# A change to a kernel

A Trainium2 kernel in Tile for eight cores. Each change is traced through the code before it is run; then its result is given, and at the end why.

## The inputs

From the reference program:

~~~python
D_MODEL = 1024
BATCH = 1
SEQ = 512
DEPTH = 2
CTX_LEN = 256
GRID_W = 64
HEAD_DIM = 64
NA_HEADS = 8
NA_WIDTH = NA_HEADS * HEAD_DIM
NA_KH = 8
NA_KW = 16
LRU_WIDTH = D_MODEL // 2
LRU_BLOCKS = 8
LRU_BLOCK_DIM = LRU_WIDTH // LRU_BLOCKS
LRU_C = 8.0
CONV_W = 4
SWA_Q_HEADS = 8
SWA_KV_HEADS = 2
SWA_Q_WIDTH = SWA_Q_HEADS * HEAD_DIM
SWA_KV_WIDTH = SWA_KV_HEADS * HEAD_DIM
SWA_WINDOW = 128
SWA_BLOCK = 128
ROPE_BASE = 10000.0
D_FF = 4 * D_MODEL
NORM_EPS = 1e-6
MASK_VALUE = -1e30
IN_SIZES = (NA_WIDTH, NA_WIDTH, NA_WIDTH, LRU_WIDTH, LRU_WIDTH, SWA_Q_WIDTH, SWA_KV_WIDTH, SWA_KV_WIDTH, D_MODEL, D_MODEL, D_MODEL)
IN_SPLITS = tuple(sum(IN_SIZES[:i + 1]) for i in range(len(IN_SIZES) - 1))
IN_WIDTH = sum(IN_SIZES)
BRANCH_SIZES = (NA_WIDTH, LRU_WIDTH, SWA_Q_WIDTH)
BRANCH_SPLITS = (NA_WIDTH, NA_WIDTH + LRU_WIDTH)
MIX_WIDTH = sum(BRANCH_SIZES)
kernel_name = 'hybrid_natten_rglru_swa_prefix_dit'
_drawn_inputs = setup_float32
def setup_float32(seed: int = 0) -> dict:
    key = jax.random.key(0)
    ks = jax.random.split(key, 24)
    f32 = jnp.float32
    L = DEPTH
    def nrm(k, shape, s):
        return s * jax.random.normal(k, shape, f32)
    u = jax.random.uniform(ks[16], (L, 2, LRU_WIDTH), f32, 0.9, 0.999)
    a0 = u ** (1.0 / LRU_C)
    lru_lambda = jnp.log(a0) - jnp.log1p(-a0)
    return {
        'x': nrm(ks[0], (BATCH, SEQ, D_MODEL), 1.0),
        'c': nrm(ks[1], (BATCH, D_MODEL), 1.0),
        'ctx': nrm(ks[2], (BATCH, CTX_LEN, D_MODEL), 1.0),
        'c_ctx': nrm(ks[3], (D_MODEL,), 1.0),
        'w_mod': nrm(ks[4], (L, D_MODEL, 6 * D_MODEL), 0.5 * D_MODEL ** -0.5),
        'b_mod': nrm(ks[5], (L, 6 * D_MODEL), 0.02),
        'norm1_g': 1.0 + nrm(ks[6], (L, D_MODEL), 0.05),
        'norm2_g': 1.0 + nrm(ks[7], (L, D_MODEL), 0.05),
        'w_in': nrm(ks[8], (L, D_MODEL, IN_WIDTH), D_MODEL ** -0.5),
        'na_rpb': nrm(ks[9], (L, NA_HEADS, 2 * NA_KH - 1, 2 * NA_KW - 1), 0.1),
        'conv_w': nrm(ks[10], (L, CONV_W, LRU_WIDTH), CONV_W ** -0.5),
        'conv_b': nrm(ks[11], (L, LRU_WIDTH), 0.01),
        'lru_wa': nrm(ks[12], (L, 2, LRU_BLOCKS, LRU_BLOCK_DIM, LRU_BLOCK_DIM), LRU_BLOCK_DIM ** -0.5),
        'lru_ba': nrm(ks[13], (L, 2, LRU_WIDTH), 0.01),
        'lru_wx': nrm(ks[14], (L, 2, LRU_BLOCKS, LRU_BLOCK_DIM, LRU_BLOCK_DIM), LRU_BLOCK_DIM ** -0.5),
        'lru_bx': nrm(ks[15], (L, 2, LRU_WIDTH), 0.01),
        'lru_lambda': lru_lambda,
        'swa_sink': nrm(ks[17], (L, SWA_Q_HEADS), 0.5),
        'w_branch': nrm(ks[18], (L, MIX_WIDTH, D_MODEL), NA_WIDTH ** -0.5),
        'w_out': nrm(ks[19], (L, D_MODEL, D_MODEL), D_MODEL ** -0.5),
        'w_ff1': nrm(ks[20], (L, D_MODEL, D_FF), D_MODEL ** -0.5),
        'w_ff2': nrm(ks[21], (L, D_FF, D_MODEL), D_FF ** -0.5),
        'final_g': 1.0 + nrm(ks[22], (D_MODEL,), 0.05),
    }
def setup_float32(seed=0):
    import zlib
    import numpy as np
    out = dict(_drawn_inputs(seed))
    spreads = {}
    factors = {'na_rpb': 35.434, 'conv_b': 3.243, 'lru_ba': 64.0, 'lru_bx': 38.828, 'swa_sink': 64.0}
    for name, (base, spread) in spreads.items():
        noise = np.random.default_rng([zlib.crc32(name.encode()), seed]).standard_normal(out[name].shape)
        drawn = base * np.exp(spread * noise) if base else spread * noise
        out[name] = jnp.asarray(drawn.astype(out[name].dtype))
    for name, factor in factors.items():
        out[name] = (out[name] * factor).astype(out[name].dtype)
    return out
def setup_inputs():
    return {k: jnp.asarray(v).astype(jnp.bfloat16) for k, v in setup_float32(0).items()}
~~~

## The kernel

This version passes the check below. Parts that the changes do not touch are left out, as marked.

~~~python
import numpy as np
import ml_dtypes
import concourse.bass as bass
from concourse import mybir
AF = mybir.ActivationFunctionType
OP = mybir.AluOpType
BF = mybir.dt.bfloat16
F32 = mybir.dt.float32
PS = bass.MemoryType.PSUM
G8 = [list(range(8))]
RANKS = ("core_a", "core_b", "hbm")
NEG = -1e30
# ... lines 13 to 20 stand in the diff
        "lru_wa": (None, None, RANKS, None, None),
        "lru_ba": (None, None, RANKS),
        "lru_wx": (None, None, RANKS, None, None),
        "lru_bx": (None, None, RANKS),
        "lru_lambda": (None, None, RANKS),
        "swa_sink": (None, RANKS),
        "w_branch": (None, None, RANKS),
        "w_ff1": (None, None, RANKS),
        "w_ff2": (None, RANKS, None),
    }
def _tables():
# ... lines 32 to 40 left out
    for v, b in enumerate((0, 1, 3)):
        for p in range(128):
            qc = 16 * b + p // 8
            st = min(max(qc - 8, 0), 48)
# ... lines 45 to 52 left out
    row, col = (t // 64).astype(np.float32), (t % 64).astype(np.float32)
# ... lines 54 to 62 left out
def kernel(tc, ins, outs):
    nc = tc.nc
    V, A, P, T = nc.vector, nc.scalar, nc.gpsimd, nc.tensor
    tb_np, tf_np = _tables()
    tb_d = nc.inline_tensor(tb_np, name="tabs_b")
    tf_d = nc.inline_tensor(tf_np, name="tabs_f")
    import contextlib
# ... lines 70 to 112 stand in the diff
        def after(dmas, ins_):
            for d in dmas:
                tc.add_manual_dep(d.ins, ins_.ins.name, SYNC, reason="load after")
        pid = nc.sync.partition_id()
        kvo = nc.sync.snap((pid // 4) * 64)
        o64 = nc.sync.snap(pid * 64)
        o128 = nc.sync.snap(pid * 128)
        SRC = [(2560, o64, 64), (3072, kvo, 64), (0, o64, 64), (512, o64, 64), (1024, o64, 64), (3200, kvo, 64),
               (1536, o64, 64), (2048, o64, 64), (3328, o128, 128), (4352, o128, 128), (5376, o128, 128)]
        def load_win(l):
            win[l] = cp.tile([128, 8, 896], BF, name=f"win{l}", tag="win")
            w = ins["w_in"][l].rearrange("(k p) f -> p k f", p=128)
            col = [sum(n for _, _, n in SRC[:i]) for i in range(len(SRC))]
            ds = []
            for i in (6, 7, 0, 1, 2, 3, 4, 5, 8, 9, 10):
                base, off, n = SRC[i]
                ds.append(nc.sync.dma_start(out=win[l][:, :, col[i]:col[i] + n], in_=w[:, :, bass.ds(off + base, n)]))
            return ds
        def load_rest(l):
            wbr[l] = cp.tile([128, 3, 4, 128], BF, name=f"wbr{l}", tag="wbr")
            wout[l] = cp.tile([128, 8, 1024], BF, name=f"wout{l}", tag="wA")
            wf1[l] = cp.tile([128, 8, 512], BF, name=f"wf1{l}", tag="wf1")
            wf2[l] = cp.tile([128, 4, 1024], BF, name=f"wf2{l}", tag="wf2")
            ds = []
            dma = lambda **k: ds.append(nc.sync.dma_start(**k))
            dma(out=wbr[l][:], in_=ins["w_branch"][l].rearrange("(g p c) n -> p g c n", p=128, c=4))
            for i in range(4):
                dma(out=wout[l][:, 2 * i:2 * i + 2, :],
                                  in_=ins["w_out"][l].rearrange("(k p) f -> p k f", p=128)[:, 2 * i:2 * i + 2, :])
            for i in range(2):
                dma(out=wf1[l][:, 4 * i:4 * i + 4, :],
                                  in_=ins["w_ff1"][l].rearrange("(k p) f -> p k f", p=128)[:, 4 * i:4 * i + 4, :])
            for i in range(2):
                dma(out=wf2[l][:, 2 * i:2 * i + 2, :],
                                  in_=ins["w_ff2"][l].rearrange("(k p) f -> p k f", p=128)[:, 2 * i:2 * i + 2, :])
# ... lines 148 to 154 stand in the diff
            dma(out=rows2[8:10, 0:64], in_=ins["conv_b"][:])
            dma(out=rows2[8:10, 64:128], in_=ins["conv_b"][:])
            dma(out=rows2[10:12, :], in_=ins["lru_ba"].rearrange("l d c -> l (d c)"))
            dma(out=rows2[12:14, :], in_=ins["lru_bx"].rearrange("l d c -> l (d c)"))
            dma(out=rows2[14:16, :], in_=ins["lru_lambda"].rearrange("l d c -> l (d c)"))
            for i, nm in enumerate(("lru_wa", "lru_wx")):
                dma(out=wlru[:, i, :, :, :].rearrange("c l d e -> c (l d) e"), in_=ins[nm].rearrange("l d n c e -> c (l d n) e"))
# ... lines 162 to 167 stand in the diff
                    dma(out=raw[qr:128:8, l, :, :], in_=src)
        rows2 = cp.tile([40, 128], BF, name="rows2")
        V.memset(rows2[:], 0.0)
        sink_row = cp.tile([1, 2], BF, name="sink_row")
        padr = cp.tile([15, 2, 64], BF, name="padr")
        pad_d = nc.dram_tensor("pad_d", [15, 2, 64], BF)
        raw = cp.tile([128, 2, 8, 32], BF, name="raw")
        idb = tb[:, 0:128]
        idf = cp.tile([128, 128], F32, name="idf")
        V.tensor_copy(out=idf[:], in_=idb)
        ones = cp.tile([128, 128], BF, name="ones")
        V.memset(ones[:], 1.0)
        om = cp.tile([128, 1], BF, name="om")
# ... lines 181 to 200 stand in the diff
        NA_ = 8 * NT
        xT = {}
        for s in "cab":
            pt = ptt.tile([128, 8, NT], BF, name="xt", tag="ptt")
            for k in range(8):
                T.transpose(pt[:, k, :], xin[s][:, k * 128:(k + 1) * 128], idb[0:NT, 0:NT])
            xT[s] = cp.tile([128, 8, NT], F32, name=f"x0{s}", tag="x" + s, bufs=2)
            V.tensor_copy(out=xT[s][:], in_=pt[:])
        modf = [cp.tile([128, 6, 8, 2], F32, name=f"modf{l}") for l in range(2)]
# ... lines 210 to 228 stand in the diff
            V.tensor_scalar(out=gh[l][:], in0=modf[l][:, 2, :, :], scalar1=0.5, scalar2=None, op0=OP.mult)
        def norm(s, x, gain, shift, name, dt=BF):
# ... lines 231 to 252 stand in the diff
        WH = {"a": 0, "b": 0, "c": 1}
        def gather_h(s, h, name):
            n = NT
            H = wk.tile([128, 8, 8, n], BF, name=name, tag="big" + s, bufs=2)
            with tc.collective(replica_groups=G8, shared_outs=[H[:]], sems=1, stream="h" + s) as cc:
                cc.remote_dma_broadcast_einops(H[:].rearrange("p r k t -> p r (k t)"), h[:].rearrange("p k t -> p (k t)"),
# ... lines 259 to 265 stand in the diff
            for v, (j0, w) in enumerate(((8, 24), (0, 32), (0, 24))):
                P.tensor_tensor(out=nb[:, v, 256:256 + 8 * w].rearrange("p (j r) -> p r j", r=8), in0=raw[:, l, :, ::-1][:, :, j0:j0 + w],
                                in1=tb[:, 384 + 32 * v + j0:384 + 32 * v + j0 + w].unsqueeze(1).to_broadcast([128, 8, w]), op=OP.add)
            return nb
        late_ins = {}
        def late_consts():
            p2 = ptt.tile([128, 40], BF, name="p2", tag="ptt")
            T.transpose(p2[:], rows2[:], idb[0:40, 0:40])
            V.tensor_copy(out=prm2[:], in_=p2[:])
            lam = prm2[:, LAM:LAM + 2]
# ... lines 276 to 302 left out
        rot = {"S": 0, "M": 0, "N": 0, "C": 0}
        def copy_out(i, out, in_):
            if i % 2:
                V.tensor_copy(out=out, in_=in_)
            else:
                A.copy(out=out, in_=in_)
        def attend(kind, sink, pieces, masks, vchunks, y_out):
# ... lines 310 to 315 left out
            col = 0
            for pc, mk in zip(pieces, masks):
# ... lines 318 to 323 left out
                m = wk.tile([128, 1], F32, name="mx", bufs=6)
                init = mx[:] if mx is not None else (sink if sink is not None else 1e30)
                V.tensor_tensor_reduce(out=buf[:, col:col + n], in0=s[:, 0:n], in1=mk, scale=-1.0, scalar=init,
                                       op0=OP.add, op1=OP.min, accum_out=m[:])
                mx = m
                col += n
            w = col + (1 if sink is not None else 0)
            pr = wk.tile([128, 642], BF, name="pr", bufs=2)
            sm = wk.tile([128, 1], F32, name="sm", bufs=4)
# ... lines 333 to 339 stand in the diff
            ptb = wk.tile([128, 5, 128], BF, name="ptb", bufs=2)
            i = 0
            while i < len(vchunks):
                j = i
                while j < len(vchunks) and vchunks[j][1] == vchunks[i][1]:
                    j += 1
                kk = vchunks[i][1]
                copy_out(rot["N"] + rot["S"] + rot["M"] + i, ptb[0:kk, i:j, :], pt[0:kk, i:j, :])
                i = j
            for i, (o, kk, v) in enumerate(vchunks):
                T.matmul(y_out, v, ptb[0:kk, i, :], start=(i == 0), stop=(i == len(vchunks) - 1))
        STR = "cab"
        HALF = {"a": 0, "b": 1}
        OFF = {"c": 0, "a": 256, "b": 512}
        def start_layer(s, l):
            h = norm(s, xT[s], g1p[l][:, :, WH[s]], modf[l][:, 0, :, WH[s]], "h1" + s)
            return gather_h(s, h, "H" + s)
        H = {}
        hops = {}
# ... lines 359 to 380 stand in the diff
                    T.matmul(p[0:m, :], win[l][:, k, c0:c0 + m], H[s][:, :, k, :], start=(k == 0), stop=(k == 7))
                return p
            xpc = wk.tile([64, 259], BF, name="xpc")
            xpl = wk.tile([64, 515], BF, name="xpl")
            for xp, n in ((xpc, 256), (xpl, 512)):
                P.memset(xp[:, 0:2], 0.0)
                P.memset(xp[:, n + 2:n + 3], 0.0)
# ... lines 388 to 402 left out
            def conv_gates(xp, o, n):
                pu = acc((128, n))
                for i in range(4):
                    T.matmul(pu[:], dw[:, l, i, :, :].rearrange("p a b -> p (a b)"), xp[:, i:i + n], start=(i == 0), stop=(i == 3))
                op = A.activation(out=u[:, o:o + n], in_=pu[:], func=AF.Identity, bias=prm2[:, CB + l:CB + 1 + l])
                for i, dst in ((0, tr), (1, ti)):
                    pg = acc((128, n))
# ... lines 410 to 415 stand in the diff
                ls = slice(256 * h_, 256 * h_ + 256) if s != "c" else None
                p = proj(s, 384)
                A.copy(out=(xpc[:, 2:258] if s == "c" else xpl[:, 2 + 256 * h_:258 + 256 * h_]), in_=p[0:64, :])
                if need_q:
                    V.tensor_copy(out=gbx[:, OFF[s]:OFF[s] + 256], in_=p[64:128, :])
                if s == "c":
                    conv_gates(xpc, 0, 256)
                p = proj(s, 0)
# ... lines 424 to 448 left out
                if s == "c":
                    A.copy(out=vTc[:], in_=p[:])
                    pv = ptt.tile([128, 2, 128], BF, name="pv", tag="ptt")
                    for i in range(2):
                        T.transpose(pv[:, i, :], vTc[:, 128 * i:128 * i + 128], idb)
                    V.tensor_copy(out=vc[:], in_=pv[:])
                else:
                    V.tensor_copy(out=vT[0:64, :].rearrange("p (c r) -> p r c", r=8)[:, 4 * h_:4 * h_ + 4, :], in_=rm(p[0:64, :]))
                    A.copy(out=vT[64:128, ls], in_=p[64:128, :])
# ... lines 458 to 463 stand in the diff
            bb = wk.tile([128, 768], BF, name="bb")
            A.activation(out=Th[:], in_=tr[:], func=AF.Tanh, bias=hc[:, 0, l:l + 1], scale=hc[:, 0, l:l + 1])
            A.activation(out=E[:], in_=tr[:], func=AF.Exp, bias=hc[:, 2, l:l + 1], scale=hc[:, 2, l:l + 1])
            A.activation(out=av[:], in_=tr[:], func=AF.Exp, bias=hc[:, 1, l:l + 1], scale=hc[:, 1, l:l + 1])
            V.scalar_tensor_tensor(out=E[:], in0=E[:], scalar=1.0, in1=Th[:], op0=OP.add, op1=OP.mult)
            V.scalar_tensor_tensor(out=bb[:], in0=ti[:], scalar=1.0, in1=u[:], op0=OP.add, op1=OP.mult)
            A.activation(out=mu[:], in_=E[:], func=AF.Sqrt, scale=0.25)
            V.tensor_tensor(out=bb[:], in0=bb[:], in1=mu[:], op=OP.mult)
# ... lines 472 to 474 left out
            V.tensor_tensor_scan(out=hh[64:128, 767:255:-1], data0=av[64:128, 767:255:-1], data1=bb[64:128, 767:255:-1],
                                 initial=hh[64:128, 0:1], op0=OP.mult, op1=OP.add)
            f0 = 256 if last else 0
            gq = wk.tile([64, 768], F32, name="gq", tag="t3", bufs=5)
            gt = wk.tile([64, 768], BF, name="gt")
            A.activation(out=gq[:, f0:], in_=gbx[:, f0:], func=AF.Square)
            P.tensor_scalar(out=gq[:, f0:], in0=gq[:, f0:], scalar1=0.044715, scalar2=1.0, op0=OP.mult, op1=OP.add)
            P.tensor_tensor(out=gq[:, f0:], in0=gq[:, f0:], in1=gbx[:, f0:], op=OP.mult)
            A.activation(out=gt[:, f0:], in_=gq[:, f0:], func=AF.Tanh, scale=0.7978845608028654)
# ... lines 484 to 492 stand in the diff
            def send_y(s, g):
                with tc.collective(replica_groups=G8, shared_outs=[Y[s][g][:]], sems=1, stream=f"y{s}{g}") as cc:
                    cc.remote_dma_broadcast_einops(Y[s][g][:], yT[s][g][:], remote_sem=cc.sems[0],
                                                   repeat="R (p g) t -> S (R p) g t", sizes={"g": 4, "p": 16})
                    cc.wait_inc(cc.sems[0], 16, acquire=[Y[s][g][:]])
            for s in streams:
# ... lines 499 to 585 stand in the diff
                    for i in range(2):
                        attend("C", None if g == 0 else nsk, [[(q[:, 128 * i:128 * i + 128], k[:], 256)]], [m1[:, 0:256]],
# ... lines 588 to 593 stand in the diff
                T.transpose(vnp[0:w, b, :], vT[0:64, c0:c0 + w], idb[0:64, 0:64])
            V.tensor_copy(out=vna[:, 1:4, :], in_=vnp[:, 1:4, :])
            V.tensor_copy(out=vna[0:64, 0, :], in_=vnp[0:64, 0, :])
            V.tensor_copy(out=vna[0:64, 4, :], in_=vnp[0:64, 4, :])
            vsp = ptt.tile([128, 4, 64], BF, name="vsp", tag="ptt")
            vsw = wk.tile([128, 4, 64], BF, name="vsw")
            for b in range(4):
                T.transpose(vsp[:, b, :], vT[64:128, 128 * b:128 * b + 128], idb[64:128, 64:128])
            V.tensor_copy(out=vsw[:], in_=vsp[:])
            py = pyy.tile([64, 512], F32, name="py", tag="py")
# ... lines 604 to 614 left out
            def swa(n, yo):
# ... lines 616 to 620 left out
                for i, bl in enumerate(range(lo, hi)):
                    vch.append((256 + 128 * i, 128, vsw[:, bl, :]))
                if n == 0:
                    attend("S", nsk, [[cx, kb(0, 2)]], [m0[:]], vch, yo)
                elif n == 3:
# ... lines 626 to 635 stand in the diff
                    n = 2 * HALF[s] + i
# ... lines 637 to 654 stand in the diff
~~~

## The check

Each version is built for the chip and then run in the instruction-level simulator with its race detector on. The run must end, and the outputs must be finite and agree with the reference within bounds. A version can fail by a data race, a semaphore race, a deadlock, NaN or inf, wrong values, a read of memory that it has not written, or a refusal by the build. The simulator fills memory that was never written with NaN and refuses most reads of bytes that still belong to an earlier tile. Tile gives a tile its slot at its first write; tiles of one tag take their slots in the order in which the code first writes them, while other ready work may be reordered; a deadlock over slots is found when the kernel is built.

## Change 1, to the kernel above

~~~diff
--- before.py
+++ after.py
@@ -13,8 +13,9 @@
 def input_shard_spec():
     return {
         "ctx": (None, RANKS, None),
-        "w_mod": (None, None, RANKS),
-        "b_mod": (None, RANKS),
+        "c": (None, RANKS),
+        "c_ctx": (RANKS,),
+        "w_mod": (None, RANKS, None),
         "na_rpb": (None, RANKS, None, None),
         "conv_w": (None, None, RANKS),
         "conv_b": (None, RANKS),
@@ -70,43 +71,40 @@
     with contextlib.ExitStack() as es:
         cp = es.enter_context(tc.tile_pool(name="const", bufs=1))
         wk = es.enter_context(tc.tile_pool(name="work", bufs=1))
-        pa = es.enter_context(tc.tile_pool(name="pa", bufs=3, space=PS))
+        pa = es.enter_context(tc.tile_pool(name="pa", bufs=2, space=PS))
+        pch = es.enter_context(tc.tile_pool(name="pch", bufs=1, space=PS))
         pss = es.enter_context(tc.tile_pool(name="pss", bufs=2, space=PS))
         ptt = es.enter_context(tc.tile_pool(name="ptt", bufs=2, space=PS))
         pyy = es.enter_context(tc.tile_pool(name="pyy", bufs=1, space=PS))
+        chain = pch.tile([128, 512], F32, name="chain")
+        STAT = {"c": 256, "a": 320, "b": 384}
         def acc(shape=(128, 512), dt=F32):
             return pa.tile(list(shape), dt, name="acc", tag="acc")
+        r1 = lambda ap: ap.rearrange("(k p) -> k p", p=128)
+        cT = cp.tile([128, 2], BF, name="cT")
+        nc.sync.dma_start(out=cT[:, 0:1], in_=ins["c"][0].rearrange("(p o) -> p o", o=1))
+        nc.sync.dma_start(out=cT[:, 1:2], in_=ins["c_ctx"].rearrange("(p o) -> p o", o=1))
+        wmod = [cp.tile([128, 6144], BF, name=f"wmod{l}", tag="wmod") for l in range(1)] + [None]
+        def load_wmod(l, a, b):
+            if wmod[l] is None:
+                wmod[l] = cp.tile([128, 6144], BF, name=f"wmod{l}", tag="wmod")
+            return nc.sync.dma_start(out=wmod[l][:, a:b], in_=ins["w_mod"][l][:, a:b])
+        load_wmod(0, 0, 2048)
+        xin = {s: wk.tile([32, 1024], BF, name="xin" + s, tag="big" + s, bufs=2) for s in "cab"}
+        tb = cp.tile([128, 736], BF, name="tb")
+        rows = cp.tile([112, 128], BF, name="rows")
+        nc.scalar.dma_start(out=tb[:], in_=tb_d[:])
+        nc.sync.dma_start(out=xin["c"][:], in_=ins["ctx"][0])
+        nc.scalar.dma_start(out=rows[0:96, :], in_=ins["b_mod"].rearrange("l (j p) -> (l j) p", p=128))
+        nc.scalar.dma_start(out=rows[96:112, :], in_=ins["norm1_g"].rearrange("l (k p) -> (l k) p", p=128))
+        o32 = nc.sync.snap(nc.sync.partition_id() * 32)
+        nc.sync.dma_start(out=xin["a"][:], in_=ins["x"][0, bass.ds(o32, 32), :])
+        nc.sync.dma_start(out=xin["b"][:], in_=ins["x"][0, bass.ds(o32 + 256, 32), :])
         warm = cp.tile([1, 1], F32, name="warm")
         V.memset(warm[:], 0.0)
         A.activation(out=warm[:], in_=warm[:], func=AF.Tanh)
-        rows = cp.tile([96, 128], BF, name="rows")
-        V.memset(rows[:], 0.0)
-        r1 = lambda ap: ap.rearrange("(k p) -> k p", p=128)
-        nc.sync.dma_start(out=rows[0:8, :], in_=ins["c"][0].rearrange("(k p) -> k p", p=128))
-        nc.sync.dma_start(out=rows[8:16, :], in_=r1(ins["c_ctx"]))
-        xin = {s: wk.tile([32, 1024], BF, name="xin" + s, tag="big" + s, bufs=2) for s in "cab"}
-        tb = cp.tile([128, 736], BF, name="tb")
-        o32 = nc.scalar.snap(nc.scalar.partition_id() * 32)
-        nc.scalar.dma_start(out=xin["c"][:], in_=ins["ctx"][0])
-        nc.scalar.dma_start(out=tb[:], in_=tb_d[:])
-        nc.scalar.dma_start(out=xin["a"][:], in_=ins["x"][0, bass.ds(o32, 32), :])
-        nc.scalar.dma_start(out=xin["b"][:], in_=ins["x"][0, bass.ds(o32 + 256, 32), :])
-        wmod = [None, None]
-        def load_wmod(l, n=4):
-            wmod[l] = cp.tile([128, 8, 768], BF, name=f"wmod{l}", tag="wA")
-            ds = []
-            for i in range(n):
-                s = 8 // n
-                ds.append(nc.sync.dma_start(
-                    out=wmod[l][:, i * s:(i + 1) * s, :],
-                    in_=ins["w_mod"][l].rearrange("(k p) f -> p k f", p=128)[:, i * s:(i + 1) * s, :]))
-            return ds
-        load_wmod(0)
-        nc.scalar.dma_start(out=rows[68:80, :], in_=ins["b_mod"].rearrange("l (j p) -> (l j) p", p=128))
-        nc.scalar.dma_start(out=rows[16:32, :], in_=ins["norm1_g"].rearrange("l (k p) -> (l k) p", p=128))
         pad = cp.tile([15, 2, 64], BF, name="pad")
         V.memset(pad[:], 0.0)
-        nc.scalar.dma_start(out=pad[:, :, 16:47], in_=ins["na_rpb"].rearrange("l n r c -> r (l n) c"))
         win, wbr, wout, wf1, wf2 = [None] * 2, [None] * 2, [None] * 2, [None] * 2, [None] * 2
         wlru = cp.tile([64, 2, 2, 2, 64], BF, name="wlru")
         SYNC = mybir.DependencyInfo(mybir.DependencyClass.Sync, mybir.DependencyReason.DATA)
@@ -148,7 +146,7 @@
             return ds
         ld_win0 = load_win(0)
         tf = cp.tile([128, 1024], F32, name="tf")
-        late = [nc.sync.dma_start(out=tf[:], in_=tf_d[:])]
+        late = []
         def small_loads():
             dma = lambda **k: late.append(nc.sync.dma_start(**k))
             dma(out=rows2[0:8, 0:64], in_=ins["conv_w"].rearrange("l i c -> (l i) c"))
@@ -162,6 +160,8 @@
             dma(out=sink_row[:], in_=ins["swa_sink"].rearrange("l n -> n l"))
             dma(out=rows2[16:32, :], in_=ins["norm2_g"].rearrange("l (k p) -> (l k) p", p=128))
             dma(out=rows2[32:40, :], in_=r1(ins["final_g"]))
+        def raw_loads():
+            dma = lambda **k: late.append(nc.sync.dma_start(**k))
             for l in range(2):
                 for qr in range(8):
                     src = bass.AP(pad_d, ((7 - qr) * 2 + l) * 64 + 9, [[1, 16], [128, 8], [1, 32]])
@@ -181,20 +181,17 @@
         V.memset(om[:], 1.0 / 1024)
         mhalf = cp.tile([64, 1], F32, name="mhalf")
         P.memset(mhalf[:], -0.5)
-        p0 = ptt.tile([128, 16], BF, name="p0", tag="ptt")
-        T.transpose(p0[:], rows[0:16, :], idb[0:16, 0:16])
-        cT = cp.tile([128, 16], F32, name="cT")
-        V.tensor_copy(out=cT[:], in_=p0[:])
-        cth = cp.tile([128, 16], F32, name="cth")
+        cth = cp.tile([128, 2], F32, name="cth")
         A.activation(out=cth[:], in_=cT[:], func=AF.Tanh, scale=0.5)
-        c1 = cp.tile([128, 16], F32, name="c1")
-        V.scalar_tensor_tensor(out=c1[:], in0=cth[:], scalar=1.0, in1=cT[:], op0=OP.add, op1=OP.mult)
-        condT = cp.tile([128, 8, 2], BF, name="condT")
-        V.tensor_scalar(out=condT[:], in0=c1[:].rearrange("p (w k) -> p k w", w=2), scalar1=0.5, scalar2=None, op0=OP.mult)
-        p1 = ptt.tile([128, 96], BF, name="p1", tag="ptt")
-        T.transpose(p1[:], rows[:], idb[0:96, 0:96])
-        prm = cp.tile([128, 96], F32, name="prm")
-        V.tensor_copy(out=prm[:], in_=p1[:])
+        condT = cp.tile([128, 2], BF, name="condT")
+        V.scalar_tensor_tensor(out=condT[:], in0=cth[:], scalar=1.0, in1=cT[:], op0=OP.add, op1=OP.mult)
+        nc.scalar.dma_start(out=pad[:, :, 16:47], in_=ins["na_rpb"].rearrange("l n r c -> r (l n) c"))
+        p1 = ptt.tile([128, 112], BF, name="p1", tag="ptt")
+        T.transpose(p1[:], rows[:], idb[0:112, 0:112])
+        prm = cp.tile([128, 16], F32, name="prm")
+        b8 = cp.tile([128, 96], F32, name="b8")
+        V.tensor_scalar(out=b8[:], in0=p1[:, 0:96], scalar1=0.125, scalar2=None, op0=OP.mult)
+        V.tensor_copy(out=prm[:], in_=p1[:, 96:112])
         prm2 = cp.tile([128, 40], F32, name="prm2")
         NG2, FG, CW, CB, HB, LAM = 16, 32, 0, 8, 10, 14
         NT = 32
@@ -210,19 +207,23 @@
         g1p = [cp.tile([128, 8, 2], F32, name=f"g1p{l}") for l in range(2)]
         g2p = [cp.tile([128, 8, 2], F32, name=f"g2p{l}") for l in range(2)]
         gh = [cp.tile([128, 8, 2], F32, name=f"gh{l}") for l in range(2)]
-        def modulation(l):
-            pm = acc((128, 6, 2))
-            for j in range(6):
-                for k in range(8):
-                    T.matmul(pm[:, j, :], wmod[l][:, k, j * 128:(j + 1) * 128], condT[:, k, :], start=(k == 0), stop=(k == 7))
-            ms = cp.tile([128, 6, 2], F32, name=f"ms{l}")
-            V.tensor_tensor(out=ms[:], in0=pm[:], in1=prm[:, 68 + 6 * l:74 + 6 * l].unsqueeze(2).to_broadcast([128, 6, 2]), op=OP.add)
-            flat = modf[l][:].rearrange("p i k w -> p (i k w)").rearrange("p (r f) -> p r f", r=8)
-            with tc.collective(replica_groups=G8, shared_outs=[modf[l][:]], sems=1, stream="m") as cc:
-                cc.remote_dma_broadcast_einops(flat, ms[:].rearrange("p j w -> p (j w)"), remote_sem=cc.sems[0], repeat="R p f -> S p R f")
-                cc.wait_inc(cc.sems[0], 16, acquire=[modf[l][:]])
-            V.scalar_tensor_tensor(out=g1p[l][:], in0=modf[l][:, 1, :, :], scalar=1.0,
-                                   in1=prm[:, 16 + 8 * l:24 + 8 * l].unsqueeze(2).to_broadcast([128, 8, 2]), op0=OP.add, op1=OP.mult)
+        def modulation(l, i0, i1):
+            j0, n = 8 * i0, 8 * (i1 - i0)
+            pm = acc((128, 48, 2))
+            for j in range(n):
+                T.matmul(pm[:, j, :], wmod[l][:, (j0 + j) * 128:(j0 + j + 1) * 128], condT[:], start=True, stop=True)
+            ms = cp.tile([128, 48, 2], F32, name=f"ms{l}{i0}", tag="ms")
+            V.scalar_tensor_tensor(out=ms[:, 0:n, :], in0=pm[:, 0:n, :], scalar=0.5,
+                                   in1=b8[:, 48 * l + j0:48 * l + j0 + n].unsqueeze(2).to_broadcast([128, n, 2]), op0=OP.mult, op1=OP.add)
+            mall = cp.tile([128, 8, 2 * n], F32, name=f"mall{l}{i0}", tag="mall")
+            with tc.collective(replica_groups=G8, shared_outs=[mall[:]], sems=1, stream="m") as cc:
+                cc.remote_dma_broadcast_einops(mall[:], ms[:, 0:n, :].rearrange("p j w -> p (j w)"), remote_sem=cc.sems[0], repeat="R p f -> S p R f")
+                cc.wait_inc(cc.sems[0], 16, acquire=[mall[:]])
+            V.tensor_reduce(out=modf[l][:, i0:i1, :, :].rearrange("p i k w -> p (i k w)"), in_=mall[:].rearrange("p r f -> p f r"),
+                            axis=mybir.AxisListType.X, op=OP.add)
+            if i0 == 0:
+                V.scalar_tensor_tensor(out=g1p[l][:], in0=modf[l][:, 1, :, :], scalar=1.0,
+                                       in1=prm[:, 8 * l:8 + 8 * l].unsqueeze(2).to_broadcast([128, 8, 2]), op0=OP.add, op1=OP.mult)
         def modulation2(l):
             V.scalar_tensor_tensor(out=g2p[l][:], in0=modf[l][:, 4, :, :], scalar=1.0,
                                    in1=prm2[:, NG2 + 8 * l:NG2 + 8 + 8 * l].unsqueeze(2).to_broadcast([128, 8, 2]), op0=OP.add, op1=OP.mult)
@@ -231,22 +232,22 @@
             n = NT
             sq = wk.tile([128, 8, n], BF, name="sq" + s)
             A.activation(out=sq[:], in_=x[:], func=AF.Square)
-            st = acc((n, 1))
+            st = chain[0:n, STAT[s]:STAT[s] + 1]
             for k in range(8):
-                T.matmul(st[:], sq[:, k, :], om[:], start=(k == 0), stop=(k == 7))
+                T.matmul(st, sq[:, k, :], om[:], start=(k == 0), stop=(k == 7))
             ms = wk.tile([n, 1], F32, name="ms" + s)
-            V.tensor_scalar(out=ms[:], in0=st[:], scalar1=1e-6, scalar2=None, op0=OP.add)
+            V.tensor_scalar(out=ms[:], in0=st, scalar1=1e-6, scalar2=None, op0=OP.add)
             rs = wk.tile([n, 1], F32, name="rs" + s)
             P.tensor_tensor(out=rs[:], in0=ms[:], in1=mhalf[0:n, :], op=OP.pow)
-            bc = acc((128, n))
-            T.matmul(bc[:], rs[:].to_broadcast([n, 128]), idf[0:n, 0:n], start=True, stop=True)
+            bc = chain[:, STAT[s] + 32:STAT[s] + 64]
+            T.matmul(bc, rs[:].to_broadcast([n, 128]), idf[0:n, 0:n], start=True, stop=True)
             xg = wk.tile([128, 8, n], F32, name="xg" + s, tag="fx" + s)
             V.tensor_tensor(out=xg[:], in0=x[:], in1=gain.unsqueeze(2).to_broadcast([128, 8, n]), op=OP.mult)
             h = wk.tile([128, 8, n], dt, name=name, tag="h" + s)
             if shift is None:
-                V.tensor_tensor(out=h[:], in0=xg[:], in1=bc[:].unsqueeze(1).to_broadcast([128, 8, n]), op=OP.mult)
+                V.tensor_tensor(out=h[:], in0=xg[:], in1=bc.unsqueeze(1).to_broadcast([128, 8, n]), op=OP.mult)
                 return h
-            V.tensor_tensor(out=xg[:], in0=xg[:], in1=bc[:].unsqueeze(1).to_broadcast([128, 8, n]), op=OP.mult)
+            V.tensor_tensor(out=xg[:], in0=xg[:], in1=bc.unsqueeze(1).to_broadcast([128, 8, n]), op=OP.mult)
             hlast[0] = V.tensor_tensor(out=h[:], in0=xg[:], in1=shift.unsqueeze(2).to_broadcast([128, 8, n]), op=OP.add)
             return h
         hlast = [None]
@@ -259,7 +260,7 @@
                                                remote_sem=cc.sems[0], repeat="R p f -> S p R f")
                 cc.wait_inc(cc.sems[0], 16, acquire=[H[:]])
             return H
-        modulation(0)
+        modulation(0, 0, 2)
         def na_bias(l):
             nb = cp.tile([128, 3, 512], BF, name=f"nab{l}", tag="nab")
             P.memset(nb[:, :, 0:256], 0.0)
@@ -333,7 +334,10 @@
             A.activation(out=pr[:, 0:w], in_=buf[:, 0:w], func=AF.Exp, bias=mx[:], scale=-1.0, accum_out=sm[:])
             ri = wk.tile([128, 1], F32, name="ri", bufs=4)
             V.reciprocal(out=ri[:], in_=sm[:])
-            V.tensor_scalar(out=pr[:, 0:col], in0=pr[:, 0:col], scalar1=ri[:], scalar2=None, op0=OP.mult)
+            if sum(rot.values()) % 2:
+                P.tensor_tensor(out=pr[:, 0:col], in0=pr[:, 0:col], in1=ri[:].to_broadcast([128, col]), op=OP.mult)
+            else:
+                V.tensor_scalar(out=pr[:, 0:col], in0=pr[:, 0:col], scalar1=ri[:], scalar2=None, op0=OP.mult)
             pt = ptt.tile([128, 5, 128], BF, name="pt", tag="ptt")
             for i, (o, kk, _) in enumerate(vchunks):
                 T.transpose(pt[0:kk, i, :], pr[:, o:o + kk], idb)
@@ -359,22 +363,19 @@
         for s in STR:
             H[s] = start_layer(s, 0)
             hops[s] = hlast[0]
-        after(ld_win0[4:6], hops["c"])
-        after(ld_win0[6:8], hops["a"])
-        after(ld_win0[8:], hops["b"])
+        after(ld_win0[8:], hops["c"])
         V.tensor_copy(out=padr[:], in_=pad[:, :, ::-1])
         nc.sync.dma_start(out=pad_d[:], in_=padr[:])
+        nc.sync.dma_start(out=tf[:], in_=tf_d[:])
         small_loads()
         hc, hb, dw, nsink, m1, m0 = late_consts()
-        load_wmod(1)
-        modulation(1)
-        modulation2(0)
+        load_wmod(0, 2048, 6144)
+        ldr0 = load_rest(0)
+        raw_loads()
         cm_ = lambda t, h: t[:].rearrange("p (c r) -> p r c", r=8)[:, 4 * h:4 * h + 4, :]
         CH = [(0, 64), (64, 128), (192, 128), (320, 128), (448, 64)]
         for l in range(2):
             last = l == 1
-            if l == 0:
-                load_rest(0)
             def proj(s, c0, m=128):
                 p = acc((128, NA_))
                 for k in range(8):
@@ -410,6 +411,92 @@
                     T.matmul(pg[:], wlru[:, i, l, :, :].rearrange("p a b -> p (a b)"), u[0:64, o:o + n], start=True, stop=True)
                     A.activation(out=dst[:, o:o + n], in_=pg[:], func=AF.Tanh, bias=hb[:, 2 * i + l:2 * i + l + 1], scale=0.5)
                 return op
+            streams = "ab" if last else "cab"
+            yT = {s: [wk.tile([64, NA_], BF, name=f"y{g}{s}") for g in range(3)] for s in streams}
+            Y = {s: [wk.tile([128, 4, NA_], BF, name=f"Y{g}{s}") for g in range(3)] for s in streams}
+            tg, pr3, M, xn = {}, {}, {}, {}
+            def gates(s):
+                for g in (1, 0, 2):
+                    p = proj(s, 512 + 128 * g)
+                    tg[s, g] = wk.tile([128, NA_], BF, name=f"tg{g}{s}", tag="tg" + s, bufs=3)
+                    A.activation(out=tg[s, g][:], in_=p[:], func=AF.Tanh, scale=0.5)
+            def merge(s):
+                ts = []
+                for g in (1, 0, 2):
+                    p = acc((128, NA_))
+                    for c in range(4):
+                        T.matmul(p[:], wbr[l][:, g, c, :], Y[s][g][:, c, :], start=(c == 0), stop=(c == 3))
+                    t_ = wk.tile([128, NA_], BF, name=f"pb{g}{s}", tag="pb" + s, bufs=3)
+                    V.scalar_tensor_tensor(out=t_[:], in0=tg[s, g][:], scalar=1.0, in1=p[:], op0=OP.add, op1=OP.mult)
+                    ts.append(t_)
+                V.tensor_tensor(out=ts[0][:], in0=ts[0][:], in1=ts[1][:], op=OP.add)
+                V.tensor_tensor(out=ts[0][:], in0=ts[0][:], in1=ts[2][:], op=OP.add)
+                M[s] = wk.tile([128, 8, NT], BF, name="M" + s)
+                with tc.collective(replica_groups=G8, shared_outs=[M[s][:]], sems=1, stream="q" + s) as cc:
+                    cc.remote_dma_broadcast_einops(M[s][:], ts[0][:], remote_sem=cc.sems[0], rearrange="R p (S t) -> S p R t", sizes={"t": NT})
+                    cc.wait_inc(cc.sems[0], 16, acquire=[M[s][:]])
+            def residual(s, po, gate, x, name):
+                t2 = wk.tile([128, 8, NT], F32, name="t2" + s, tag="fx" + s)
+                V.tensor_tensor(out=t2[:], in0=po, in1=gate.unsqueeze(2).to_broadcast([128, 8, NT]), op=OP.mult)
+                out = cp.tile([128, 8, NT], F32, name=name, tag="x" + s, bufs=2)
+                V.tensor_tensor(out=out[:], in0=x[:], in1=t2[:], op=OP.add)
+                return out
+            def outproj(s):
+                po = chain[:, 0:256].rearrange("p (c t) -> p c t", c=8)
+                for c in range(8):
+                    for k in range(8):
+                        T.matmul(po[:, c, :], wout[l][:, k, 128 * c:128 * c + 128], M[s][:, k, :], start=(k == 0), stop=(k == 7))
+                xn[s] = residual(s, po, gh[l][:, :, WH[s]], xT[s], f"xa{l}{s}")
+                h = norm(s, xn[s], g2p[l][:, :, WH[s]], modf[l][:, 3, :, WH[s]], "h2" + s)
+                H[s] = gather_h(s, h, "G" + s)
+            rcv = {}
+            relu1 = []
+            def ffn(s):
+                act = []
+                for f in range(2):
+                    p = acc((128, 2, NA_))
+                    for e in range(2):
+                        for k in range(8):
+                            T.matmul(p[:, e, :], wf1[l][:, k, 256 * f + 128 * e:256 * f + 128 * e + 128], H[s][:, :, k, :], start=(k == 0), stop=(k == 7))
+                    rl = wk.tile([128, 2, NA_], BF, name="rl" + s, tag="rl", bufs=2)
+                    relu1.append(A.activation(out=rl[:], in_=p[:], func=AF.Relu))
+                    a_ = wk.tile([128, 2, NA_], BF, name=f"act{f}{s}", tag="act", bufs=4)
+                    V.tensor_tensor(out=a_[:], in0=rl[:], in1=rl[:], op=OP.mult)
+                    act.append(a_)
+                snd = wk.tile([128, 8, 8, NT], BF, name="snd" + s, tag="big" + s, bufs=2)
+                for c in range(0, 8, 2):
+                    p = acc((128, 2, NA_))
+                    for e in range(2):
+                        for f in range(4):
+                            T.matmul(p[:, e, :], wf2[l][:, f, 128 * (c + e):128 * (c + e) + 128], act[f // 2][:, f % 2, :], start=(f == 0), stop=(f == 3))
+                    copy_out(c // 2, snd[:, :, c:c + 2, :].rearrange("p r c t -> p c r t"), p[:].rearrange("p c (r t) -> p c r t", r=8))
+                rcv[s] = wk.tile([128, 8, 8, NT], BF, name="rcv" + s, tag="big" + s, bufs=2)
+                with tc.collective(replica_groups=G8, shared_outs=[rcv[s][:]], sems=1, stream="f" + s) as cc:
+                    cc.remote_dma_broadcast_einops(rcv[s][:].rearrange("p r c t -> p r (c t)"), snd[:].rearrange("p r c t -> p r (c t)"),
+                                                   remote_sem=cc.sems[0], rearrange="R p S f -> S p R f")
+                    cc.wait_inc(cc.sems[0], 16, acquire=[rcv[s][:]])
+            def ffn_sum(s):
+                po = chain[:, 0:256].rearrange("p (c t) -> p c t", c=8)
+                for r in range(8):
+                    T.matmul(chain[:, 0:256], idb, rcv[s][:, r, :, :].rearrange("p c t -> p (c t)"), start=(r == 0), stop=(r == 7))
+                xT[s] = residual(s, po, modf[l][:, 5, :, WH[s]], xn[s], f"xb{l}{s}")
+                if not last:
+                    H[s] = start_layer(s, 1)
+                else:
+                    output(s)
+            def output(s):
+                h = norm(s, xT[s], prm2[:, FG:FG + 8], None, "hf" + s)
+                pf = ptt.tile([NT, 8, 128], BF, name="pf", tag="ptt")
+                for k in range(8):
+                    T.transpose(pf[:, k, :], h[:, k, :], idb)
+                of = wk.tile([NT, 1024], BF, name="of" + s, tag="big" + s, bufs=2)
+                V.tensor_copy(out=of[:], in_=pf[:].rearrange("p k f -> p (k f)"))
+                oa = cp.tile([NT, 8, 1024], BF, name="oa" + s, tag="wA")
+                with tc.collective(replica_groups=G8, shared_outs=[oa[:]], sems=1, stream="o" + s) as cc:
+                    cc.remote_dma_broadcast_einops(oa[:], of[:], remote_sem=cc.sems[0], repeat="R p f -> S p R f")
+                    cc.wait_inc(cc.sems[0], 16, acquire=[oa[:]])
+                o = 256 * HALF[s]
+                nc.sync.dma_start(out=outs[0][0, o:o + 256, :].rearrange("(r p) f -> p r f", r=8), in_=oa[:])
             for s in STR:
                 need_q = s != "c" or not last
                 h_ = HALF.get(s)
@@ -458,6 +545,12 @@
             uop = conv_gates(xpl, 256, 512)
             if last:
                 after(load_rest(1), uop)
+            else:
+                gates("c")
+                modulation(0, 2, 6)
+                modulation2(0)
+                load_wmod(1, 0, 6144)
+                ldw1 = load_win(1)
             t3 = lambda nm: wk.tile([128, 768], F32, name=nm, tag="t3", bufs=5)
             E, Th, av = t3("E"), t3("Th"), t3("av")
             mu = wk.tile([128, 768], BF, name="mu")
@@ -484,9 +577,6 @@
             V.scalar_tensor_tensor(out=gt[:, f0:], in0=gt[:, f0:], scalar=1.0, in1=gbx[:, f0:], op0=OP.add, op1=OP.mult)
             hs = wk.tile([64, 768], F32, name="hs", tag="t3", bufs=5)
             V.tensor_tensor(out=hs[:, f0:], in0=hh[0:64, f0:], in1=hh[64:128, f0:], op=OP.add)
-            streams = "ab" if last else "cab"
-            yT = {s: [wk.tile([64, NA_], BF, name=f"y{g}{s}") for g in range(3)] for s in streams}
-            Y = {s: [wk.tile([128, 4, NA_], BF, name=f"Y{g}{s}") for g in range(3)] for s in streams}
             for s in streams:
                 V.scalar_tensor_tensor(out=yT[s][1][:], in0=hs[:, OFF[s]:OFF[s] + NA_], scalar=0.5,
                                        in1=gt[:, OFF[s]:OFF[s] + NA_], op0=OP.mult, op1=OP.mult)
@@ -499,87 +589,6 @@
                 send_y(s, 1)
             nab = na_bias(l)
             nsk = nsink[:, l:l + 1]
-            tg, pr3, M, xn = {}, {}, {}, {}
-            def gates(s):
-                for g in (1, 0, 2):
-                    p = proj(s, 512 + 128 * g)
-                    tg[s, g] = wk.tile([128, NA_], BF, name=f"tg{g}{s}", tag="tg" + s, bufs=4)
-                    A.activation(out=tg[s, g][:], in_=p[:], func=AF.Tanh, scale=0.5)
-            def merge(s):
-                ts = []
-                for g in (1, 0, 2):
-                    p = acc((128, NA_))
-                    for c in range(4):
-                        T.matmul(p[:], wbr[l][:, g, c, :], Y[s][g][:, c, :], start=(c == 0), stop=(c == 3))
-                    t_ = wk.tile([128, NA_], BF, name=f"pb{g}{s}", tag="pb" + s, bufs=3)
-                    V.scalar_tensor_tensor(out=t_[:], in0=tg[s, g][:], scalar=1.0, in1=p[:], op0=OP.add, op1=OP.mult)
-                    ts.append(t_)
-                V.tensor_tensor(out=ts[0][:], in0=ts[0][:], in1=ts[1][:], op=OP.add)
-                V.tensor_tensor(out=ts[0][:], in0=ts[0][:], in1=ts[2][:], op=OP.add)
-                M[s] = wk.tile([128, 8, NT], BF, name="M" + s)
-                with tc.collective(replica_groups=G8, shared_outs=[M[s][:]], sems=1, stream="q" + s) as cc:
-                    cc.remote_dma_broadcast_einops(M[s][:], ts[0][:], remote_sem=cc.sems[0], rearrange="R p (S t) -> S p R t", sizes={"t": NT})
-                    cc.wait_inc(cc.sems[0], 16, acquire=[M[s][:]])
-            def residual(s, po, gate, x, name):
-                t2 = wk.tile([128, 8, NT], F32, name="t2" + s, tag="fx" + s)
-                V.tensor_tensor(out=t2[:], in0=po[:], in1=gate.unsqueeze(2).to_broadcast([128, 8, NT]), op=OP.mult)
-                out = cp.tile([128, 8, NT], F32, name=name, tag="x" + s, bufs=2)
-                V.tensor_tensor(out=out[:], in0=x[:], in1=t2[:], op=OP.add)
-                return out
-            def outproj(s):
-                po = acc((128, 8, NT))
-                for c in range(8):
-                    for k in range(8):
-                        T.matmul(po[:, c, :], wout[l][:, k, 128 * c:128 * c + 128], M[s][:, k, :], start=(k == 0), stop=(k == 7))
-                xn[s] = residual(s, po, gh[l][:, :, WH[s]], xT[s], f"xa{l}{s}")
-                h = norm(s, xn[s], g2p[l][:, :, WH[s]], modf[l][:, 3, :, WH[s]], "h2" + s)
-                H[s] = gather_h(s, h, "G" + s)
-            rcv = {}
-            relu1 = []
-            def ffn(s):
-                act = []
-                for f in range(4):
-                    p = acc((128, NA_))
-                    for k in range(8):
-                        T.matmul(p[:], wf1[l][:, k, 128 * f:128 * f + 128], H[s][:, :, k, :], start=(k == 0), stop=(k == 7))
-                    rl = wk.tile([128, NA_], BF, name="rl" + s, tag="pb" + s, bufs=3)
-                    relu1.append(A.activation(out=rl[:], in_=p[:], func=AF.Relu))
-                    a_ = wk.tile([128, NA_], BF, name=f"act{f}{s}", tag="tg" + s, bufs=4)
-                    V.tensor_tensor(out=a_[:], in0=rl[:], in1=rl[:], op=OP.mult)
-                    act.append(a_)
-                snd = wk.tile([128, 8, 8, NT], BF, name="snd" + s, tag="big" + s, bufs=2)
-                for c in range(8):
-                    p = acc((128, NA_))
-                    for f in range(4):
-                        T.matmul(p[:], wf2[l][:, f, 128 * c:128 * c + 128], act[f][:], start=(f == 0), stop=(f == 3))
-                    copy_out(c, snd[:, :, c, :], p[:].rearrange("p (r t) -> p r t", r=8))
-                rcv[s] = wk.tile([128, 8, 8, NT], BF, name="rcv" + s, tag="big" + s, bufs=2)
-                with tc.collective(replica_groups=G8, shared_outs=[rcv[s][:]], sems=1, stream="f" + s) as cc:
-                    cc.remote_dma_broadcast_einops(rcv[s][:].rearrange("p r c t -> p r (c t)"), snd[:].rearrange("p r c t -> p r (c t)"),
-                                                   remote_sem=cc.sems[0], rearrange="R p S f -> S p R f")
-                    cc.wait_inc(cc.sems[0], 16, acquire=[rcv[s][:]])
-            def ffn_sum(s):
-                po = acc((128, 8, NT))
-                for r in range(8):
-                    T.matmul(po[:].rearrange("p c t -> p (c t)"), idb, rcv[s][:, r, :, :].rearrange("p c t -> p (c t)"), start=(r == 0), stop=(r == 7))
-                xT[s] = residual(s, po, modf[l][:, 5, :, WH[s]], xn[s], f"xb{l}{s}")
-                if not last:
-                    H[s] = start_layer(s, 1)
-                else:
-                    output(s)
-            def output(s):
-                h = norm(s, xT[s], prm2[:, FG:FG + 8], None, "hf" + s)
-                pf = ptt.tile([NT, 8, 128], BF, name="pf", tag="ptt")
-                for k in range(8):
-                    T.transpose(pf[:, k, :], h[:, k, :], idb)
-                of = wk.tile([NT, 1024], BF, name="of" + s, tag="big" + s, bufs=2)
-                V.tensor_copy(out=of[:], in_=pf[:].rearrange("p k f -> p (k f)"))
-                oa = wk.tile([NT, 8, 1024], BF, name="oa", bufs=1)
-                with tc.collective(replica_groups=G8, shared_outs=[oa[:]], sems=1, stream="o" + s) as cc:
-                    cc.remote_dma_broadcast_einops(oa[:], of[:], remote_sem=cc.sems[0], repeat="R p f -> S p R f")
-                    cc.wait_inc(cc.sems[0], 16, acquire=[oa[:]])
-                o = 256 * HALF[s]
-                nc.sync.dma_start(out=outs[0][0, o:o + 256, :].rearrange("(r p) f -> p r f", r=8), in_=oa[:])
             if not last:
                 for g, q, k, v0 in ((0, qaC, kaC, 0), (2, qsC, ksC, 64)):
                     py = pyy.tile([64, 512], F32, name="py", tag="py")
@@ -588,6 +597,8 @@
                                [(0, 128, vc[:, 0, v0:v0 + 64]), (128, 128, vc[:, 1, v0:v0 + 64])], py[:, 128 * i:128 * i + 128])
                     V.tensor_copy(out=yT["c"][g][:], in_=py[:, 0:256])
                     send_y("c", g)
+                merge("c")
+                outproj("c")
             vnp = ptt.tile([128, 5, 64], BF, name="vnp", tag="ptt")
             vna = wk.tile([128, 5, 64], BF, name="vna")
             for b, (c0, w) in enumerate(CH):
@@ -626,10 +637,6 @@
                     attend("S", nsk, [[cx, kb(2, 4)]], [m1[:]], vch, yo)
                 else:
                     attend("M", nsk, [[cx, kb(n - 1, n + 1)], [kb(n + 1, n + 2)]], [m1[:], m0[:, 384:512]], vch, yo)
-            if not last:
-                gates("c")
-                merge("c")
-                outproj("c")
             py = pyy.tile([64, 512], F32, name="py", tag="py")
             for s in "ab":
                 for i in range(2):
@@ -637,18 +644,15 @@
                     swa(n, py[:, 128 * n:128 * n + 128])
                 copy_out(HALF[s], yT[s][2][:], py[:, 256 * HALF[s]:256 * HALF[s] + 256])
                 send_y(s, 2)
+            for s in "ab":
                 gates(s)
+            if not last:
+                modulation(1, 0, 6)
+                modulation2(1)
             merge("a")
-            if not last:
-                ffn("c")
+            merge("b")
             outproj("a")
-            merge("b")
             outproj("b")
-            ffn("a")
-            if not last:
-                after(load_win(1), relu1[0])
-                modulation2(1)
-                ffn_sum("c")
-            ffn("b")
-            ffn_sum("a")
-            ffn_sum("b")
+            for s in streams:
+                ffn(s)
+                ffn_sum(s)
~~~

### Trace

1. The diff, in order.
- Shard spec: `c` and `c_ctx` are now sharded, and `w_mod` is sharded by rows. `b_mod` is whole.
- Pools: `pa` goes from 3 to 2 buffers. `pch` adds one bank, holding `chain`.
- Head loads: `cT`, `wmod` (own tag), `rows` [112,128], and `xin` on the sync queue.
- `tf` moves later, and `raw_loads` is split from `small_loads`.
- `condT`, `b8` and `prm` are new or reshaped.
- `modulation(l, i0, i1)` sums over ranks through `mall`.
- `norm` uses columns of `chain`.
- `attend` has a GpSimd branch.
- `after` calls are thinned.
- The branch functions move earlier in the layer. `ffn` works in pairs with tags `rl` and `act`; `oa` takes tag `wA`.
- `gates("c")`, `modulation`, `load_wmod(1)` and `load_win(1)` now stand in the layer, after `conv_gates`.
- The tail is reordered.

2. PSUM space. `pa` 2, `pch` 1, `pss` 2, `ptt` 2 and `pyy` 1 make 8 banks, the chip's count. The new `acc((128, 2, NA_))` is 2·256·4 = 2048 bytes, exactly one bank, and each matmul writes 256 columns of it. `pm` is 48·2·4 = 384 bytes.

3. Shapes at the head. Each core has 128 of the 1024 entries of `c`, so `"(p o) -> p o"` gives [128,1], and the two DMAs fill both columns of `cT`. `w_mod[l]` is [128,6144], matching `wmod` [128,6144]. `b_mod` is 2·48 = 96 rows and `norm1_g` is 16, so all 112 rows are written and the removed memset is not missed. `p1` is [128,112], its transpose using `idb[0:112, 0:112]`; `b8` takes 96 columns and `prm` 16.

4. Is the modulation value the same? `condT` is (1+tanh(c/2))·c, and `scalar=0.5` in `ms` restores silu. Each core adds b/8, and the sum over eight ranks gives b once. For (0,0,2): j0=0, n=16, columns 0 to 2047, which `load_wmod(0, 0, 2048)` wrote. For (0,2,6): j0=16, n=32, last column 48·128=6144, written by the second load. For (1,0,6): n=48, all columns loaded. Index j = 8i+k matches `modf` as `"p i k w"`. `mall` viewed `"p f r"` reduces r into 2n fp32 values, and the `i0:i1` slice holds the same count. The values agree.

5. Are `modf` parts read before they are written? `start_layer(s, 0)` reads part 0, and `g1p` part 1; (0,0,2) wrote these. `modulation2(0)` reads 2 and 4 after (0,2,6), and `outproj("c")` with part 3 follows. `prm2` comes from `late_consts()`, called earlier. `modulation(1, 0, 6)` precedes `ffn_sum`, where `start_layer(s, 1)` reads. Every read has its writer ahead.

6. `chain` in one bank: `po` columns 0–255; statistics for c at 256 with bc 288–319, a at 320 with 352–383, b at 384 with 416–447. These are disjoint within 512 columns. The danger is in the flags: the Trainium skill's PSUM page states that a `first_mm` matmul clears written bits over the whole bank in its quadrants, so a `start=True` landing inside another open group would make that group's next matmul overwrite. In program order, st runs k=0..7 without a break, bc is one matmul, each c of `po` runs k=0..7 and closes, and `ffn_sum` runs r=0..7 and closes. A later start clears only bits; finished data stays. So the question is whether the scheduler can slide st of stream a into `po` of stream b. `chain` is a single tile, and Tile's tracker works by bank within a tensor: two TensorE instructions keep queue order, and different engines are serialized. That keeps groups whole, provided that the queue order is the traced one. A small doubt remains, since this is the first bank here shared between independent streams.

7. `chain` reads: V reads `st`, `bc` and `po` in the bank where T writes another stream. The same bank-level tracking puts waits there, so no collision is left. Partitions: st uses [0:32] and is read on the same [0:32].

8. `win` tag, one slot. `load_win(1)` is traced right after `gates("c")`, while `gates("a")` and `gates("b")` read `win[0]` later in the code. `proj` takes `win[l]` with l=0, so those name the old tile. Does the new load overwrite it, or hang? The release of a tile depends on all its accessors, the later ones included, so the DMA waits for the matmuls of `gates("b")`. Those need `H["b"]`, tiles of `acc` in order, and what comes ahead of them: `modulation(0, 2, 6)`, `merge("c")`, and the `wbr0` and `wmod0` loads, all traced before `load_win(1)`. None reads `win1`. Should the sync queue be held by this wait? The scheduler already passes over unready loads: `after(ld_win0[8:], hops["c"])` makes earlier-traced DMAs wait for a later instruction. No cycle appears.

9. `wmod` tag, one slot: `wmod1` is first written after `modulation(0, 2, 6)`, the last reader of `wmod0`. `ms` and `mall` are reused in trace order, each with its collective's `acquire` before the reduce. The collective's shared output orders remote writers against the old reader.

10. `wA`: `wout0`, `wout1`, `oa` a, `oa` b. `outproj("b")` of layer 1 precedes both `ffn`, so `wout1` can be released; `oa` b waits for the output DMA of a. `big`+s keeps two slots through H, G, snd, rcv: snd needs H released (`gates` done), rcv needs G released (`ffn` matmuls done), and neither waits on a successor.

11. `acc` with two slots: each user shown writes, is read out, and is released before a third is needed: `pm`, `proj`, `pu`, `pg`, `merge`, `ffn`. `tg` has three per stream, read in `merge`; `act` four with two per stream, no longer taking `tg` slots; `rl` two. No loop holds more than its tag has.

12. GpSimd in `attend`: `pr` and `ri` are SBUF tiles and the multiplication is in place, so no PSUM operand reaches GpSimd. `pr[:, 0:col]` was written by the Exp. V reads bf16 PSUM in `p1`, which is legal; no new PSUM output is narrower than its transposed input.

13. `tf`, `pad`, `raw`: `tf` is loaded before `late_consts()`. `pad` is memset, then loaded, then copied to `padr` and `pad_d`; `raw_loads` follows the `pad_d` write, and `na_bias` reads `raw` in the layer. SBUF: `oa` leaves `wk` (16 KiB) while `wmod` adds 12 KiB, `act`/`rl` 6 KiB less 1.5 KiB of `tg`, and `mall` 3 KiB; growth is about 4 KiB and the total cannot be formed.

14. Tail: `ffn_sum("c")` in layer 0 gives `H["c"]` for layer 1; `streams` is "ab" when last, so `output` runs for a and b only. `snd` and `p` views both have shape (p, 2, 8, 32).

15. Weighing. No certain fault was found. The riskiest access is the shared `chain` bank, closed by whole groups in program order on one tile with TensorE queue order; next is `win1` traced before the last readers of `win0`, closed by the release over all accessors. The forecast is a pass, with residual risk in wrong values or a slot deadlock.

Verdict before the run: it passes the check (chance of passing: 75 in 100).

### Result

The version passed the check.

## Why change 1 passed

A near version read memory that it had not written, or went out of bounds:

~~~text
concourse.bass_interp.WorkerFailure: Worker process crashed during simulation: 1 (exit code 1), 2 (exit code 1), 3 (exit code 1), 5 (exit code 1), 7 (exit code 1), 8 (exit code 1)
Worker 1 raised RuntimeError: Attempt to read data for sbuf tensor modf0_213 (id: 34) accessed memory that's uninitialized
(The other workers' errors are in this exception's `raised`, and on stderr.)
~~~

From that version to this one:

~~~diff
--- before.py
+++ after.py
@@ -373,5 +373,4 @@
         ldr0 = load_rest(0)
         raw_loads()
-        modulation2(0)
         cm_ = lambda t, h: t[:].rearrange("p (c r) -> p r c", r=8)[:, 4 * h:4 * h + 4, :]
         CH = [(0, 64), (64, 128), (192, 128), (320, 128), (448, 64)]
~~~

The near version broke at the split of `modulation`. The head now calls `modulation(0, 0, 2)`, whose reduce writes only `modf[l][:, i0:i1, :, :]`, parts 0 and 1 of six. `modulation2(0)` reads `modf[l][:, 4, :, :]` and, for `gh`, `modf[l][:, 2, :, :]`. Parts 2 to 5 of layer 0 are written by `modulation(0, 2, 6)`, inside the layer after `gates("c")`.

The passing version puts `modulation2(0)` directly after that call. The first users of `g2p[0]`, `gh[0]` and part 3 are in `outproj("c")`, traced later still.

The near version also had `modulation2(0)` after `raw_loads()`, before the layer loop. There parts 2 and 4 have no earlier writer, so no dependency can hold the read back; the message names `modf0_213` as uninitialized. The message does not name the reading instruction, but the two versions differ in that one line alone, so the read is made by the early `modulation2(0)`.

The check refuses most reads of memory that the version has not written, this one among them. Tile finds the writers of a read among the accesses already traced, so a first writer traced later cannot hold the read back.

On a chip. No chip run of this version is shown, and a pass in the simulator leaves that open.

The trace in hindsight. The forecast was right. Step 5 decided it: it lists `modf` parts that calls write and read, and places `modulation2(0)` after (0,2,6), the order that the near version's extra, early call broke.

Step 13's "growth is about 4 KiB" rounds up: its own items, minus 16, plus 12, plus 6, minus 1.5, plus 3, give 3.5 KiB. They omit `ms` and other small tiles.

Step 6 left a doubt about groups in the `chain` bank; the passing run settles it for the simulator only. Its reason, "the first bank here shared between independent streams", is false: `py` already holds the columns of streams a and b in one bank, through `py[:, 128 * n:128 * n + 128]`. The run also settles the slot doubts of steps 8 to 11 at build. Step 8 is false where it lists `merge("c")` among the work traced before `load_win(1)`: it is traced later, after the `attend` calls of stream c. It reads `wbr[l]` and not `win1`, so the conclusion stands. Nor does `load_win(1)` come "right after" `gates("c")`: `modulation(0, 2, 6)`, `modulation2(0)` and `load_wmod(1, 0, 6144)` stand between. Its remark that the scheduler passes over unready loads agrees with the check, by which other ready work may be reordered.

To carry over. When a change splits one producer call into calls that fill parts of a buffer, list for each consumer the parts it reads, and check that the call writing those parts is traced before it, including any older copy of the consumer call left behind.
